# A change to a kernel

A Trainium2 kernel in Tile. Each change is traced through the code before it is run; then its result is given, and at the end why.

## The inputs

From the reference program:

~~~python
D_MODEL = 1024
BATCH = 1
SEQ = 2048
DEPTH = 1
DEC_BATCH = 8
DEC_SEQ = 4
PAST_LEN = 16384
PAGE_SIZE = 128
D_MIX = D_MODEL
D_RWKV = D_MIX // 2
D_POOL = D_MIX - D_RWKV
HEAD_SIZE = 64
N_HEADS = D_RWKV // HEAD_SIZE
D_DECAY_LORA = 64
D_AAA_LORA = 64
POOL_WINDOWS = (2, 4, 8, 16)
N_POOL_GROUPS = len(POOL_WINDOWS)
POOL_GROUP = D_POOL // N_POOL_GROUPS
POOL_BUF = max(POOL_WINDOWS) - 1
D_SHIFT = 3 * D_RWKV + D_DECAY_LORA + D_AAA_LORA
D_IN = D_SHIFT + D_RWKV + 2 * D_POOL
NORM_EPS = 1e-6
GN_EPS = 64e-5
L2_EPS = 1e-12
kernel_name = "hymba_rwkv7_pool_decode_step"
_drawn_inputs = setup_inputs
def setup_inputs(seed: int = 0) -> dict:
    key = jax.random.key(seed)
    ks = jax.random.split(key, 24)
    n = jax.random.normal
    L = DEPTH
    return {
        "x_prompt": n(ks[0], (BATCH, SEQ, D_MODEL), jnp.float32),
        "x_sample": n(ks[1], (DEC_BATCH, DEC_SEQ, D_MODEL), jnp.float32),
        "state_shift": n(ks[2], (L, DEC_BATCH, D_SHIFT), jnp.float32),
        "state_wkv": 0.3 * n(ks[3], (L, DEC_BATCH, N_HEADS, HEAD_SIZE, HEAD_SIZE), jnp.float32),
        "state_pool": n(ks[4], (L, DEC_BATCH, POOL_BUF, D_POOL), jnp.float32),
        "norm_w": 1.0 + 0.05 * n(ks[5], (L, D_MODEL), jnp.float32),
        "w_in": n(ks[6], (L, D_MODEL, D_IN), jnp.float32) * D_MODEL ** -0.5,
        "mu_shift": jax.random.uniform(ks[7], (L, D_SHIFT), jnp.float32),
        "w_decay_b": 0.1 * n(ks[8], (L, D_DECAY_LORA, D_RWKV), jnp.float32) * D_DECAY_LORA ** -0.5,
        "w0": n(ks[9], (L, D_RWKV), jnp.float32),
        "w_aaa_b": 0.5 * n(ks[10], (L, D_AAA_LORA, D_RWKV), jnp.float32) * D_AAA_LORA ** -0.5,
        "a0": 0.1 * n(ks[11], (L, D_RWKV), jnp.float32),
        "k_k": 0.85 + 0.1 * n(ks[12], (L, D_RWKV), jnp.float32),
        "k_a": 1.0 + 0.1 * n(ks[13], (L, D_RWKV), jnp.float32),
        "r_k": 0.1 * n(ks[14], (L, N_HEADS, HEAD_SIZE), jnp.float32),
        "gn_w": 1.0 + 0.05 * n(ks[15], (L, D_RWKV), jnp.float32),
        "gn_b": 0.02 * n(ks[16], (L, D_RWKV), jnp.float32),
        "pool_w": n(ks[17], (L, N_POOL_GROUPS, POOL_GROUP, POOL_GROUP), jnp.float32) * POOL_GROUP ** -0.5,
        "pool_scale": 0.5 + 0.1 * n(ks[18], (L, D_POOL), jnp.float32),
        "w_out": n(ks[19], (L, D_MIX, D_MODEL), jnp.float32) * D_MIX ** -0.5,
        "norm_f": 1.0 + 0.05 * n(ks[20], (D_MODEL,), jnp.float32),
    }
def setup_inputs(seed=0):
    import zlib
    import numpy as np
    out = dict(_drawn_inputs(seed))
    spreads = {}
    factors = {'w_decay_b': 4.87, 'gn_w': 3.021, 'gn_b': 7.329}
    for name, (base, spread) in spreads.items():
        noise = np.random.default_rng([zlib.crc32(name.encode()), seed]).standard_normal(out[name].shape)
        drawn = base * np.exp(spread * noise) if base else spread * noise
        out[name] = __import__('jax').numpy.asarray(drawn.astype(out[name].dtype))
    for name, factor in factors.items():
        out[name] = (out[name] * factor).astype(out[name].dtype)
    return out
~~~

## The kernel

This version passes the check below. Parts that the changes do not touch are left out, as marked.

~~~python
import math
from contextlib import ExitStack
import concourse.bass as bass
import concourse.tile as tile
from concourse import mybir
from concourse.masks import make_identity
from concourse._compat import with_exitstack
F32 = mybir.dt.float32
F32R = mybir.dt.float32r
I32 = mybir.dt.int32
AF = mybir.ActivationFunctionType
ALU = mybir.AluOpType
P = 128
T = 2048
D = 1024
G = 512
NG = T // G
KC = D // P
NPAIR = 4
CH = 64
NCH = G // CH
# ... lines 22 to 25 left out
L2_EPS = 1e-12
WINS = (2, 4, 8, 16)
# ... lines 28 to 34 stand in the diff
    nc.vector.tensor_scalar(out=out.bitcast(I32), in0=out.bitcast(I32), scalar1=-1, scalar2=0x5F3759DF,
                            op0=ALU.mult, op1=ALU.add)
    for _ in range(iters):
        nc.vector.tensor_tensor(out=u, in0=out, in1=out, op=ALU.mult)
        nc.vector.scalar_tensor_tensor(out=u, in0=u, scalar=-0.5, in1=v, op0=ALU.mult, op1=ALU.mult)
        nc.vector.scalar_tensor_tensor(out=out, in0=u, scalar=1.5, in1=out, op0=ALU.add, op1=ALU.mult)
@with_exitstack
def tile_trunk(ctx, tc, xT, xtok, xsT, xstok, par, w_in, wlora, pool_w, w_out, norm_f, st_shift, st_wkv, st_pool,
               y_p, y_s, nsh_p, nwkv_p, npool_p, nsh_s, nwkv_s, npool_s):
    nc = tc.nc
    V, A, PE, GP = nc.vector, nc.scalar, nc.tensor, nc.gpsimd
    mult, add, sub = ALU.mult, ALU.add, ALU.subtract
    cp = ctx.enter_context(tc.tile_pool(name="cp", bufs=1))
    sb = ctx.enter_context(tc.tile_pool(name="sb", bufs=2))
    ps = ctx.enter_context(tc.tile_pool(name="ps", bufs=1, space=bass.MemoryType.PSUM))
    dr = ctx.enter_context(tc.tile_pool(name="dr", bufs=2, space=bass.MemoryType.DRAM))
    do = ctx.enter_context(tc.tile_pool(name="do", bufs=1, space=bass.MemoryType.DRAM))
    def bank(tag, name, bufs, shape=(P, 512)):
        return ps.tile(list(shape), F32, tag=tag, name=name, bufs=bufs)
    ident = cp.tile([P, P], F32, tag="ident", name="ident")
    make_identity(nc, ident)
    ones = cp.tile([P, P], F32, tag="ones", name="ones")
# ... lines 57 to 68 left out
    rmask = cp.tile([P, NCH, CH], F32, tag="rmask", name="rmask")
    GP.memset(rmask, 1.0)
    GP.memset(rmask[:, :, 0:1], 0.0)
    dmask = cp.tile([P, 8, 32], F32, tag="dmask", name="dmask")
# ... lines 73 to 76 left out
    cinv = cp.tile([P, 16], F32, tag="cinv", name="cinv")
    for t in range(16):
        GP.memset(cinv[:, t:t + 1], 1.0 / (t + 1))
    pr = cp.tile([P, NPAR], F32, tag="pr", name="pr")
    nc.sync.dma_start(pr, par)
    om = cp.tile([P, 13], F32, tag="om", name="om")
    V.tensor_scalar(out=om, in0=pr[:, MU:MU + 13], scalar1=-1.0, scalar2=1.0, op0=mult, op1=add)
    h0 = cp.tile([P, 8], F32, tag="h0", name="h0")
    V.tensor_scalar(out=h0, in0=pr[:, W0:W0 + 8], scalar1=0.5, scalar2=None, op0=mult)
    nkk = cp.tile([P, 4], F32, tag="nkk", name="nkk")
    V.tensor_scalar(out=nkk, in0=pr[:, KK:KK + 4], scalar1=-0.5, scalar2=None, op0=mult)
    hka = cp.tile([P, 4], F32, tag="hka", name="hka")
# ... lines 89 to 95 stand in the diff
    lwh = cp.tile([P, 2, 512], F32R, tag="lwh", name="lwh")
    A.activation(lwh[0:64, 0, :], lw[0:64], AF.Copy)
    A.activation(lwh[64:128, 0, :], lwx[64:128], AF.Copy)
    A.activation(lwh[0:64, 1, :], lwx[0:64], AF.Copy)
    A.activation(lwh[64:128, 1, :], lw[64:128], AF.Copy)
    lwl = cp.tile([P, 512], F32R, tag="lwl", name="lwl")
    V.tensor_tensor(out=lwl[0:64], in0=lw[0:64], in1=lwh[0:64, 0, :].bitcast(F32), op=sub)
    V.tensor_tensor(out=lwl[64:128], in0=lw[64:128], in1=lwh[64:128, 1, :].bitcast(F32), op=sub)
    pw = cp.tile([P, 4, P], F32, tag="pw", name="pw")
    nc.sync.dma_start(pw, pool_w)
    carry = cp.tile([P, 13], F32, tag="carry", name="carry")
    V.memset(carry, 0.0)
    pcarry = cp.tile([P, 4, 15], F32, tag="pcarry", name="pcarry")
    V.memset(pcarry, 0.0)
    sst = cp.tile([64, NPAIR, 2, CH], F32, tag="sst", name="sst")
    V.memset(sst, 0.0)
    lam2 = []
    for i in range(2):
        l = cp.tile([P, NCH, CH + 1], F32, tag=f"lam{i}", name=f"lam{i}")
        V.memset(l[:, :, 0:1], 1.0)
        lam2.append(l)
    o_d = do.tile([8, P, T], F32, tag="o_d", name="o_d")
    spr = cp.tile([P, NM, NS], F32, tag="spr", name="spr")
    sx = {}
    def sumsq_rstd(tiles, nm, n=P):
        k = len(tiles)
        ss = sb.tile([P, 4], F32, tag="ss", name=f"ss_{nm}")
# ... lines 123 to 125 left out
        V.tensor_scalar(out=ss[:n, :k], in0=ss[:n, :k], scalar1=1.0 / D, scalar2=NORM_EPS, op0=mult, op1=add)
        rs = sb.tile([P, 4], F32, tag="rs", name=f"rs_{nm}")
# ... lines 128 to 131 left out
        V.scalar_tensor_tensor(out=xn[:, :n], in0=x_kc, scalar=pr[:, NW + kc:NW + kc + 1], in1=rb, op0=mult, op1=mult)
        A.activation(hi, xn[:, :n], AF.Copy)
        V.tensor_tensor(out=lo, in0=xn[:, :n], in1=hi.bitcast(F32), op=sub)
# ... lines 135 to 141 left out
    def prep_x(g):
        tiles = []
        for i in range(4):
            t = sb.tile([P, D], F32, tag="xt", name=f"xt_{g}_{i}", bufs=2)
            nc.sync.dma_start(t, xtok[g * G + i * P:g * G + (i + 1) * P, :])
            tiles.append(t)
        rs = sumsq_rstd(tiles, f"g{g}")
        rb = bcast_rows(rs, 4, P, f"g{g}")
        xs = []
        for kc in range(KC):
            xr = sb.tile([P, 512], F32, tag="xr", name=f"xr_{g}_{kc}")
            nc.sync.dma_start(xr, xT[kc, :, g * G:(g + 1) * G])
            hi = sb.tile([P, 512], F32R, tag=f"xh{kc}", name=f"xh_{g}_{kc}", bufs=1)
            lo = sb.tile([P, 512], F32R, tag=f"xl{kc}", name=f"xl_{g}_{kc}", bufs=1)
            split_x(g, kc, xr, rb, 512, hi, lo, f"g{g}")
            xs.append((hi, lo))
        return xs
    def prep_sample():
        t = sb.tile([P, D], F32, tag="xt", name="xt_s", bufs=2)
        nc.sync.dma_start(t[:NS], xstok)
        rs = sumsq_rstd([t[:NS]], "s", NS)
        rb = bcast_rows(rs, 1, NS, "s")
        xr = sb.tile([P, KC, NS], F32, tag="xr", name="sxr")
        nc.sync.dma_start(xr, xsT)
        sx["h"] = cp.tile([P, KC, NS], F32R, tag="sxh", name="sxh")
        sx["l"] = cp.tile([P, KC, NS], F32R, tag="sxl", name="sxl")
        for kc in range(KC):
# ... lines 169 to 191 stand in the diff
        t1 = sb.tile([P, 512], F32, tag="t1", name=f"t1_{g}_{m}")
        A.activation(t1, pp, AF.Identity, scale=om[:, m:m + 1])
        o = sb.tile([P, 512], F32, tag=tag, name=f"{tag}_{g}_{m}", bufs=bufs)
        mu = pr[:, MU + m:MU + m + 1]
        V.scalar_tensor_tensor(out=o[:, 1:512], in0=pp[:, 0:511], scalar=mu, in1=t1[:, 1:512], op0=mult, op1=add)
        V.scalar_tensor_tensor(out=o[:, 0:1], in0=carry[:, m:m + 1], scalar=mu, in1=t1[:, 0:1], op0=mult, op1=add)
        V.tensor_copy(carry[:, m:m + 1], pp[:, 511:512])
        return o
    def lora_in(g, pp):
        xs = shift(g, 12, pp, "tmp", 3)
        sw = sb.tile([P, 512], F32R, tag="sw", name=f"sw_{g}", bufs=1)
        sa = sb.tile([P, 512], F32R, tag="sa", name=f"sa_{g}", bufs=1)
        th = sb.tile([P, 512], F32, tag="t1", name=f"lth_{g}")
        A.activation(th[0:64], xs[0:64], AF.Tanh)
        A.activation(sw[0:64], th[0:64], AF.Copy)
        V.tensor_tensor(out=sw[64:128], in0=th[0:64], in1=sw[0:64].bitcast(F32), op=sub)
        A.activation(sa[64:128], xs[64:128], AF.Copy)
        V.tensor_tensor(out=sa[0:64], in0=xs[64:128], in1=sa[64:128].bitcast(F32), op=sub)
        return sw, sa
    def lora_out(g, j, w, st):
        z = bank("mm", f"z_{g}_{j}_{w}", 2)
# ... lines 213 to 215 left out
        PE.matmul(z, lwl[r, c], st[r], start=False, stop=True)
        t = sb.tile([P, 512], F32, tag=f"th{w}", name=f"th{w}_{g}_{j}", bufs=1)
        A.activation(t, z, AF.Tanh, scale=0.5, bias=h0[:, 4 * w + j:4 * w + j + 1])
        return t
# ... lines 220 to 232 stand in the diff
        tha = lora_out(g, j, 1, sa)
        V.tensor_scalar(out=ths, in0=ths, scalar1=0.5, scalar2=0.5, op0=mult, op1=add)
        cs = sb.tile([P, 512], F32, tag="cs", name=f"cs_{nm}", bufs=1)
        V.tensor_tensor_scan(out=cs, data0=rmask.rearrange("p c t -> p (c t)"), data1=ths, initial=0.0,
                             op0=mult, op1=add)
        lam = lam2[(g * NPAIR + j) % 2]
        A.activation(lam[:, :, 1:], c3(cs), AF.Exp, scale=-DECAY_C)
        A.activation(cs, cs, AF.Exp, scale=DECAY_C)
        lc = sb.tile([P, 2, NCH], F32, tag="lc", name=f"lc_{nm}")
# ... lines 242 to 248 stand in the diff
        A.activation(kk2, k, AF.Square, scale=pr[:, KK + j:KK + j + 1])
        V.scalar_tensor_tensor(out=AR[:, 0, :, 0:64], in0=c3(k), scalar=pr[:, KK + j:KK + j + 1],
                               in1=lam[:, :, 0:CH], op0=mult, op1=mult)
        V.tensor_tensor(out=cs, in0=k, in1=cs, op=mult)
        ab = sb.tile([P, 512], F32, tag="tmp", name=f"ab_{nm}", bufs=3)
        A.activation(ab, tha, AF.Identity, scale=nkk[:, j:j + 1], bias=nkk[:, j:j + 1])
# ... lines 255 to 261 stand in the diff
        A.activation(sqs, sq, AF.Copy)
# ... lines 263 to 286 stand in the diff
                for c in range(2):
                    cc = 2 * c2 + c
                    PE.matmul(pa[:, h, c, :], BK[0:64, h, cc, :], AR[0:64, h, cc, :], start=True, stop=True)
            cr = slice(2 * c2, 2 * c2 + 2)
            A.activation(Aab[:, :, cr, :], pa[0:64, :, :, 0:64], AF.Copy)
            V.tensor_tensor(out=Arb[:, :, cr, :], in0=pa[0:64, :, :, 64:128],
# ... lines 293 to 313 stand in the diff
        X = sb.tile([P, 8, 32], F32, tag="X", name=f"X_{nm}", bufs=1)
        V.tensor_tensor(out=X, in0=dmask, in1=a2.unsqueeze(1).broadcast_to([P, 8, 32]), op=mult)
        for i in range(31):
            n, w = i // 4 + 1, 31 - i
            tm = sb.tile([P, 8, 32], F32, tag="Xt", name=f"Xt_{nm}_{i}")
# ... lines 319 to 346 stand in the diff
        Y = bank("py", f"Y_{nm}", 1, (P, NCH // 2, 2, 64))
        def stacks(c2):
            s = sb.tile([P, 2, 2, 2, 64], F32, tag="SV", name=f"SV_{nm}_{c2}")
            tr = bank("tr", f"trv_{nm}_{c2}", 1, (P, 4, 64))
            for c in range(2):
                cc = 2 * c2 + c
                PE.transpose(tr[0:64, 2 * c:2 * c + 2].rearrange("p h v -> p (h v)"),
                             v[:, cc * CH:(cc + 1) * CH], ident)
            A.activation(s[64:128].rearrange("p c h s v -> p (c h) s v"),
                         tr[0:64].unsqueeze(2).broadcast_to([64, 4, 2, 64]), AF.Copy)
            return s
        cur = stacks(0)
        A.activation(cur[0:64, 0, :, 0, :], sst[:, j], AF.Copy)
        for cc in range(NCH):
            c2, c = divmod(cc, 2)
            sv = cur[:, c]
            if cc == NCH - 1:
                dst = sst[:, j]
            elif c == 0:
                dst = cur[0:64, 1, :, 0, :]
            else:
                cur = stacks(c2 + 1)
                dst = cur[0:64, 0, :, 0, :]
            ch = bank("ch", f"ch_{nm}_{cc}", 1, (P, 4, 2, 64))
            for h in range(2):
# ... lines 372 to 380 stand in the diff
            V.tensor_tensor(out=sn, in0=ch[0:64, 2], in1=sv[0:64, :, 0, :], op=add)
            V.tensor_tensor(out=dst, in0=sn, in1=lc[0:64, :, cc:cc + 1].broadcast_to([64, 2, 64]), op=mult)
            yo = slice(64 * c, 64 * c + 64)
# ... lines 384 to 390 stand in the diff
            V.bn_stats(out=bs[:n, i, :], in_=Y[:, i, :])
        st = sb.tile([P, 4, 8], F32, tag="st", name=f"st_{nm}")
        mean, dif, var, rs = (st[:n, i, :k] for i in range(4))
        b = bs[:n, :k]
        V.tensor_tensor(out=mean, in0=b[:, :, 1], in1=b[:, :, 4], op=add)
        V.tensor_tensor(out=dif, in0=b[:, :, 1], in1=b[:, :, 4], op=sub)
        V.tensor_tensor(out=var, in0=b[:, :, 2], in1=b[:, :, 5], op=add)
        V.tensor_tensor(out=dif, in0=dif, in1=dif, op=mult)
        V.scalar_tensor_tensor(out=var, in0=dif, scalar=16.0, in1=var, op0=mult, op1=add)
# ... lines 400 to 412 stand in the diff
        o1 = sb.tile([P, 512], F32, tag="o1", name=f"o1_{nm}", bufs=1)
        V.scalar_tensor_tensor(out=o1, in0=tr, scalar=pr[:, GW + j:GW + j + 1], in1=u["bv"], op0=mult, op1=add)
        og = sb.tile([P, 512], F32, tag="og", name=f"og_{nm}")
        V.scalar_tensor_tensor(out=og, in0=o1, scalar=pr[:, GB + j:GB + j + 1], in1=u["sg"], op0=add, op1=mult)
        nc.sync.dma_start(o_d[j, :, g * G:(g + 1) * G], og)
    def pool_sums(gi, ext, n, mk):
        w = WINS[gi]
        src, lo, width = ext, 0, 1
        while width < w:
# ... lines 422 to 424 left out
            a = need - lo
            V.tensor_tensor(out=dst, in0=src[..., a:a + m], in1=src[..., a - width:a - width + m], op=add)
            src, lo, width = dst, need, 2 * width
        return src
# ... lines 429 to 435 stand in the diff
        V.tensor_copy(pcarry[:, i, :], ue[:, G:])
        cnt = [0]
        def mk(m):
            cnt[0] += 1
            t = sb.tile([P, 15 + G], F32, tag="tmp", name=f"us_{nm}_{cnt[0]}", bufs=3)
            return t[:, :m]
        tot = pool_sums(i, ue, G, mk)
        d = sb.tile([P, 512], F32, tag="o1", name=f"d_{nm}", bufs=1)
        if g == 0:
            V.tensor_scalar(out=tot[:, w - 1:], in0=tot[:, w - 1:], scalar1=1.0 / w, scalar2=None, op0=mult)
            V.tensor_tensor(out=tot[:, :w - 1], in0=tot[:, :w - 1], in1=cinv[:, :w - 1], op=mult)
            V.tensor_tensor(out=d, in0=tot, in1=ue[:, 15:], op=sub)
        else:
# ... lines 449 to 455 stand in the diff
    def b32(ap, k):
        return ap.unsqueeze(2).broadcast_to([P, k, NS])
    slabs = ["xn", "xn", "t1", "t1", "sw", "sa", "th0", "th1", "cs", "kps", "rps", "bv", "bv", "sg", "sg", "o1",
             "tmp", "tmp", "tmp", "og", "og"]
    one = ("sw", "sa", "th0", "th1", "cs", "kps", "rps", "o1")
    slab = {}
    def F(shape, nm):
        n = math.prod(shape[1:])
        if not slab or slab["at"] + n > 512:
            t = slabs.pop(0)
            slab["t"] = sb.tile([P, 512], F32, tag=t, name="slab_" + nm, bufs=1 if t in one else 3 if t == "tmp" else 2)
            slab["at"] = 0
        v = slab["t"][:shape[0], slab["at"]:slab["at"] + n]
        slab["at"] += n
        d = "abcd"[:len(shape) - 1]
# ... lines 471 to 477 stand in the diff
        for s in range(2):
# ... lines 479 to 484 left out
        GP.affine_select(out=bq, in_=bq, pattern=[[-ST, SB]], compare_op=ALU.is_ge, fill=0.0, base=0,
# ... lines 486 to 491 stand in the diff
        p13 = spr[:, 0:13, :]
# ... lines 493 to 495 left out
        nc.sync.dma_start(nsh_s, ss)
# ... lines 497 to 502 stand in the diff
        for w in range(2):
            z = bank("mm", f"s_z{w}", 2)
            rr = slice(64 * w, 64 * w + 64)
            for j in range(4):
                PE.matmul(z[:, j * NS:(j + 1) * NS], lw[rr, j * P:(j + 1) * P], lx[rr], start=True, stop=True)
            t = F([P, 4, NS], f"s_th{w}")
            o = W0 + 4 * w
            V.tensor_tensor(out=t, in0=z[:, :4 * NS].rearrange("p (j n) -> p j n", n=NS), in1=b32(pr[:, o:o + 4], 4),
# ... lines 511 to 518 stand in the diff
        cs = F([P, 4, NS], "s_cs")
        fl = lambda ap: ap.rearrange("p a b -> p (a b)")
        V.tensor_tensor_scan(out=fl(cs), data0=fl(rm), data1=fl(ths), initial=0.0, op0=mult, op1=add)
        lam = F([P, 4, SB, ST + 1], "s_lam")
# ... lines 523 to 531 stand in the diff
        kk = F([P, 4, NS], "s_kk")
        V.tensor_tensor(out=kk, in0=k, in1=b32(pr[:, KK:KK + 4], 4), op=mult)
        V.tensor_tensor(out=seq(AR[:, :, 0, :]), in0=seq(kk), in1=lam[:, :, :, 0:ST], op=mult)
        V.tensor_tensor(out=seq(AR[:, :, 1, :]), in0=seq(r), in1=lam[:, :, :, 1:], op=mult)
        V.tensor_tensor(out=kk, in0=kk, in1=kk, op=mult)
        V.tensor_tensor(out=cs, in0=k, in1=cs, op=mult)
        V.tensor_tensor(out=t, in0=tha, in1=b32(nkk, 4), op=mult)
        V.tensor_tensor(out=t, in0=t, in1=b32(nkk, 4), op=add)
        V.tensor_tensor(out=BK[:, :, 0, :], in0=cs, in1=t, op=mult)
# ... lines 541 to 546 stand in the diff
        bo = bank("mm", "s_bo", 2)
# ... lines 548 to 564 stand in the diff
            for j in range(4):
# ... lines 566 to 569 left out
            V.tensor_tensor(out=a, in0=pa[0:NS],
                            in1=bm.rearrange("p s b t -> p s (b t)").unsqueeze(1).broadcast_to([32, 8, 2, NS]),
# ... lines 572 to 577 stand in the diff
            PE.transpose(tr[0:NS, j * P:(j + 1) * P], v[:, j, :], ident)
        A.activation(vt.rearrange("p h v -> p (h v)"), tr[0:NS], AF.Copy)
        bt = F([64, 8, 64], "s_bt")
        tr = bank("tr", "s_trb", 1, (P, 8, 64))
        for j in range(4):
# ... lines 583 to 588 stand in the diff
            nc.sync.dma_start(s0, st_wkv[:, hd])
# ... lines 590 to 599 stand in the diff
            PE.matmul(pp[0:NS, hd, :], Ak[:, hd, 0, :], vt[:, hd, :], start=False, stop=True)
        d64 = dd.unsqueeze(2).broadcast_to([32, 8, 64])
        P0 = F([32, 8, 64], "s_P0")
        A.activation(P0, pp[0:NS], AF.Copy)
# ... lines 604 to 619 stand in the diff
            V.tensor_tensor(out=rh[0:32], in0=sa[:, hd:hd + 1, :].broadcast_to([32, SB, 64]), in1=bq3, op=mult)
            V.tensor_tensor(out=rh[32:64], in0=vt[:, hd:hd + 1, :].broadcast_to([32, SB, 64]), in1=bq3, op=mult)
            un = bank("mm", f"s_un{hd}", 2, (P, SB, 64))
# ... lines 623 to 625 left out
            V.tensor_tensor(out=s0, in0=un[0:64], in1=s0, op=add)
# ... lines 627 to 632 stand in the diff
        tr = bank("tr", "s_try", 1)
        for j in range(4):
            PE.transpose(tr[:, j * NS:(j + 1) * NS], yn[:, 2 * j:2 * j + 2, :].rearrange("p h v -> p (h v)"),
                         ident[0:NS, 0:NS])
        o4 = og[:, 0:4, :]
        V.tensor_tensor(out=o4, in0=tr[:, :4 * NS].rearrange("p (j n) -> p j n", n=NS), in1=b32(pr[:, GW:GW + 4], 4),
# ... lines 639 to 644 stand in the diff
        for i, ue in enumerate(ues):
# ... lines 646 to 649 left out
        po = bank("mm", "s_po", 2)
        for i in range(4):
            c = [0]
            def mk(m):
                c[0] += 1
                return sb.tile([P, SB, 20], F32, tag="pc", name=f"s_us_{i}_{c[0]}")[:, :, :m]
            ue = ues[i // 2][:, i % 2]
# ... lines 657 to 677 stand in the diff
                raw = sb.tile([P, 512], F32, tag="xr", name=f"wo_{c}_{n}")
                nc.sync.dma_start(raw, w_out[c, :, n * 512:(n + 1) * 512])
                if n == 0:
                    hi = sb.tile([P, 512], F32R, tag=f"xh{c}", name=f"woh_{c}", bufs=1)
                    lo = sb.tile([P, 512], F32R, tag=f"xl{c}", name=f"wol_{c}", bufs=1)
                else:
                    hi, lo = spots[2 * c], spots[2 * c + 1]
                A.activation(hi, raw, AF.Copy)
                V.tensor_tensor(out=lo, in0=raw, in1=hi.bitcast(F32), op=sub)
                out[c, n] = (hi, lo)
        return out
    def out_tile(o, res, dst, n, wo, nm):
        hi = sb.tile([P, KC, P], F32R, tag="wh", name=f"oh_{nm}")
        lo = sb.tile([P, KC, P], F32R, tag="wl", name=f"ol_{nm}")
        A.activation(hi[:, :, :n], o, AF.Copy, scale=0.5)
        V.scalar_tensor_tensor(out=lo[:, :, :n], in0=o, scalar=0.5, in1=hi[:, :, :n].bitcast(F32), op0=mult, op1=sub)
        x = sb.tile([P, D], F32, tag="xt", name=f"xo_{nm}", bufs=2)
        nc.sync.dma_start(x[:n], res)
        for f in range(2):
            pp = bank("pp", f"po_{nm}_{f}", 2)
            for c in range(8):
                wh, wl = wo[c, f]
# ... lines 700 to 731 stand in the diff
    import concourse.bacc as bacc
    from concourse.bass_utils import run_bass_kernel_spmd
    a = lambda v: np.asarray(v)
    c = np.ascontiguousarray
    xp = a(x_prompt).reshape(T, D)
    xs = a(x_sample).reshape(NS, D)
    vecs = [mu_shift, norm_w, w0, a0, k_k, k_a, r_k, gn_w, gn_b, pool_scale]
    par = c(np.concatenate([a(v).reshape(-1, P) for v in vecs], 0).T)
    wd, wa = a(w_decay_b)[0], a(w_aaa_b)[0]
    ins = {
        "xT": c(xp.T).reshape(KC, P, T),
        "xtok": c(xp),
        "xsT": c(xs.reshape(NS, KC, P).transpose(2, 1, 0)),
        "xstok": c(xs),
        "par": par,
        "w_in": c(a(w_in)[0].reshape(KC, P, NM, P).transpose(2, 1, 0, 3)),
        "wlora": c(np.stack([np.concatenate([wd, wa], 0), np.concatenate([wa, wd], 0)])),
# ... lines 749 to 755 left out
    outs = {
# ... lines 757 to 777 left out
~~~

## The check

Each version is built for the chip and then run in the instruction-level simulator with its race detector on. The run must end, and the outputs must be finite and agree with the reference within bounds. A version can fail by a data race, a semaphore race, a deadlock, NaN or inf, wrong values, a read of memory that it has not written, or a refusal by the build. The simulator fills memory that was never written with NaN and refuses most reads of bytes that still belong to an earlier tile. Tile gives a tile its slot at its first write; tiles of one tag take their slots in the order in which the code first writes them, while other ready work may be reordered; a deadlock over slots is found when the kernel is built. The race detector takes semaphore waits and drains, with what follows from them, as order. Queue order serves between TensorE's matmuls and transposes, except in the row-tile case below; on another engine it does not order a compute instruction's write after an earlier compute instruction's read, whatever the distance. It also counts as data races, when nothing orders them, two engines on one PSUM bank and 32-partition quadrant, reads included; two matmuls from different row tiles of one tiling mode into one bank and quadrant; and two Pool instructions in which different Q7 cores both read or both write the same 16 partitions, the cores being counted from each operand's start partition. A wait on an engine's compute instruction covers its earlier compute instructions. Most reads of SBUF or PSUM bytes last written under another tensor's name are refused, padding included.

## Change 1, to the kernel above

~~~diff
--- before.py
+++ after.py
@@ -28,7 +28,7 @@
 SB, ST = 8, 4
 NS = SB * ST
 MU, NW, W0, A0, KK, KA, RK, GW, GB, PSC, NPAR = 0, 13, 21, 25, 29, 33, 37, 41, 45, 49, 53
-def rsqrt_newton(nc, pool, out, v, shape, nm, iters=4):
+def rsqrt_newton(nc, pool, out, v, shape, nm, iters=3):
     u = pool.tile(shape, F32, tag="nwt", name=f"nwt_{nm}", bufs=2)
     nc.vector.tensor_scalar(out=out.bitcast(I32), in0=v.bitcast(I32), scalar1=1, scalar2=None,
                             op0=ALU.logical_shift_right)
@@ -89,7 +89,7 @@
     V.tensor_scalar(out=hka, in0=pr[:, KA:KA + 4], scalar1=0.5, scalar2=None, op0=mult)
     oka = cp.tile([P, 4], F32, tag="oka", name="oka")
     V.tensor_scalar(out=oka, in0=pr[:, KA:KA + 4], scalar1=-0.5, scalar2=1.0, op0=mult, op1=add)
-    lw = cp.tile([P, 512], F32, tag="lw", name="lw")
+    lw = sb.tile([P, 512], F32, tag="t1", name="lw")
     nc.sync.dma_start(lw, wlora[0])
     lwx = sb.tile([P, 512], F32, tag="t1", name="lwx")
     nc.sync.dma_start(lwx, wlora[1])
@@ -169,23 +169,28 @@
             split_x(-1, kc, xr[:, kc, :], rb[:, :NS], NS, sx["h"][:, kc, :], sx["l"][:, kc, :], "s")
     def proj(g, m, xs):
         raw = sb.tile([P, KC, P], F32, tag="wr", name=f"wr_{g}_{m}")
-        nc.sync.dma_start(raw, w_in[m])
+        nc.gpsimd.dma_start(raw, w_in[m])
         hi = sb.tile([P, KC, P], F32R, tag="wh", name=f"wh_{g}_{m}")
         lo = sb.tile([P, KC, P], F32R, tag="wl", name=f"wl_{g}_{m}")
         A.activation(hi, raw, AF.Copy)
         V.tensor_tensor(out=lo, in0=raw, in1=hi.bitcast(F32), op=sub)
         pp = bank("pp", f"pp_{g}_{m}", 2)
+        last = g == NG - 1
+        sp = bank("mm", f"sp_{m}", 2) if last else None
         for kc in range(KC):
             xh, xl = xs[kc]
-            PE.matmul(pp, hi[:, kc, :], xh, start=(kc == 0), stop=False)
+            first, end = kc == 0, kc == KC - 1
+            PE.matmul(pp, hi[:, kc, :], xh, start=first, stop=False)
+            if last:
+                PE.matmul(sp[:, :NS], hi[:, kc, :], sx["h"][:, kc, :], start=first, stop=False)
+                PE.matmul(sp[:, :NS], hi[:, kc, :], sx["l"][:, kc, :], start=False, stop=False)
             PE.matmul(pp, hi[:, kc, :], xl, start=False, stop=False)
-            PE.matmul(pp, lo[:, kc, :], xh, start=False, stop=(kc == KC - 1))
-        if g == NG - 1:
-            sp = bank("mm", f"sp_{m}", 2)
-            for kc in range(KC):
-                PE.matmul(sp[:, :NS], hi[:, kc, :], sx["h"][:, kc, :], start=(kc == 0), stop=False)
-                PE.matmul(sp[:, :NS], hi[:, kc, :], sx["l"][:, kc, :], start=False, stop=False)
-                PE.matmul(sp[:, :NS], lo[:, kc, :], sx["h"][:, kc, :], start=False, stop=(kc == KC - 1))
+            PE.matmul(pp, lo[:, kc, :], xh, start=False, stop=end)
+            if last:
+                PE.matmul(sp[:, :NS], lo[:, kc, :], sx["h"][:, kc, :], start=False, stop=end)
+            if kc % 2:
+                yield
+        if last:
             A.activation(spr[:, m, :], sp[:, :NS], AF.Copy)
         return pp
     def shift(g, m, pp, tag, bufs=2):
@@ -220,13 +225,30 @@
     def gate(g, m, pp, tag):
         t1 = sb.tile([P, 512], F32, tag="t1", name=f"gt_{g}_{m}")
         A.activation(t1, pp, AF.Tanh, scale=0.5)
-        sg = sb.tile([P, 512], F32, tag=tag, name=f"{tag}_{g}_{m}")
+        sg = sb.tile([P, 512], F32, tag=tag, name=f"{tag}_{g}_{m}", bufs=2 if tag == "sg" else 1)
         V.scalar_tensor_tensor(out=sg, in0=t1, scalar=1.0, in1=pp, op0=add, op1=mult)
         return sg
     def c3(ap):
         return ap.rearrange("p (c t) -> p c t", t=CH)
-    def pair_front(g, j, xs, lst):
-        u = {}
+    lanes = {"prod": [], "solve": [], "chain": []}
+    def step(lane, n=1):
+        q = lanes[lane]
+        for _ in range(n):
+            if not q:
+                return
+            try:
+                next(q[0])
+            except StopIteration:
+                q.pop(0)
+    def drain(lane):
+        while lanes[lane]:
+            step(lane)
+    def run(gen):
+        for i, _ in enumerate(gen):
+            step("prod")
+            step("solve")
+            step("chain", 1 + i % 2)
+    def pair_front(g, j, xs, lst, u):
         nm = f"{g}_{j}"
         sw, sa = lst
         ths = lora_out(g, j, 0, sw)
@@ -242,7 +264,7 @@
         for h in range(2):
             A.activation(lc[0:64, h, :], lam[64 * h:64 * h + 64, :, CH], AF.Copy)
         u["lc"] = lc
-        k = shift(g, 4 + j, proj(g, 4 + j, xs), "kps", 1)
+        k = shift(g, 4 + j, (yield from proj(g, 4 + j, xs)), "kps", 1)
         AR = sb.tile([P, 2, NCH, P], F32, tag="AR", name=f"AR_{nm}")
         BK = sb.tile([P, 2, NCH, P], F32, tag="BK", name=f"BK_{nm}", bufs=1)
         kk2 = sb.tile([P, 512], F32, tag="tmp", name=f"kk2_{nm}", bufs=3)
@@ -255,7 +277,7 @@
         V.tensor_tensor(out=BK[:, 0, :, 0:64], in0=c3(cs), in1=c3(ab), op=mult)
         A.activation(tha, tha, AF.Identity, scale=hka[:, j:j + 1], bias=oka[:, j:j + 1])
         V.tensor_tensor(out=BK[:, 0, :, 64:128], in0=c3(cs), in1=c3(tha), op=mult)
-        nc.gpsimd.dma_start(BK[0:64, 1], BK[64:128, 0])
+        nc.sync.dma_start(BK[0:64, 1], BK[64:128, 0])
         sq = bank("mm", f"sq_{nm}", 2)
         PE.matmul(sq, bones, kk2, start=True, stop=True)
         sqs = sb.tile([P, 512], F32, tag="tmp", name=f"sqs_{nm}", bufs=3)
@@ -263,24 +285,32 @@
         dS = dr.tile([2, 2, NCH, 32], F32, tag="dS", name=f"dS_{nm}")
         for h in range(2):
             for b in range(2):
-                nc.gpsimd.dma_start(dS[b, h:h + 1],
+                nc.sync.dma_start(dS[b, h:h + 1],
                                     sqs[64 * h:64 * h + 1].rearrange("p (c b t) -> p b c t", b=2, t=32)[:, b])
-        r = shift(g, j, proj(g, j, xs), "rps", 1)
+        r = shift(g, j, (yield from proj(g, j, xs)), "rps", 1)
         V.tensor_tensor(out=AR[:, 0, :, 64:128], in0=c3(r), in1=lam[:, :, 1:], op=mult)
-        nc.gpsimd.dma_start(AR[0:64, 1], AR[64:128, 0])
+        nc.sync.dma_start(AR[0:64, 1], AR[64:128, 0])
         prod = sb.tile([P, 512], F32, tag="tmp", name=f"prod_{nm}", bufs=3)
         V.scalar_tensor_tensor(out=c3(prod), in0=AR[:, 0, :, 64:128], scalar=pr[:, RK + j:RK + j + 1],
                                in1=BK[:, 0, :, 64:128], op0=mult, op1=mult)
+        u.update(AR=AR, BK=BK, dS=dS)
+        lanes["prod"].append(products(g, j, u))
+        v = shift(g, 8 + j, (yield from proj(g, 8 + j, xs)), "vps", 2)
+        u["v"] = v
         bo = bank("mm", f"bo_{nm}", 2)
         PE.matmul(bo, bones, prod, start=True, stop=True)
-        v = shift(g, 8 + j, proj(g, 8 + j, xs), "vps", 2)
-        u["v"] = v
         bv = sb.tile([P, 512], F32, tag="bv", name=f"bv_{nm}")
         V.tensor_tensor(out=bv, in0=bo, in1=v, op=mult)
         u["bv"] = bv
-        Arb = sb.tile([64, 2, NCH, 64], F32, tag="Arb", name=f"Arb_{nm}", bufs=1)
+        u["sg"] = gate(g, 13 + j, (yield from proj(g, 13 + j, xs)), "sg")
+    def products(g, j, u):
+        nm = f"{g}_{j}"
+        AR, BK = u["AR"], u["BK"]
+        for _ in range(2):
+            yield
+        Arb = sb.tile([64, 2, NCH, 64], F32, tag="Arb", name=f"Arb_{nm}")
         Aab = sb.tile([64, 2, NCH, 64], F32, tag="Aab", name=f"Aab_{nm}", bufs=1)
-        BKt = sb.tile([P, 2, NCH, 64], F32, tag="BKt", name=f"BKt_{nm}", bufs=1)
+        BKt = sb.tile([P, 2, NCH, 64], F32, tag="BKt", name=f"BKt_{nm}")
         for c2 in range(NCH // 2):
             pa = bank("pa", f"pa_{nm}_{c2}", 1, (P, 2, 2, P))
             for h in range(2):
@@ -293,21 +323,29 @@
                             in1=amask[0:64, 64:128].unsqueeze(1).unsqueeze(1).broadcast_to([64, 2, 2, 64]), op=mult)
             V.tensor_tensor(out=AR[64:128, :, cr, :], in0=pa[64:128],
                             in1=amask[64:128, :].unsqueeze(1).unsqueeze(1).broadcast_to([64, 2, 2, P]), op=mult)
+            yield
         for h in range(2):
             tr = bank("tr", f"trb_{nm}_{h}", 1, (P, NCH, 64))
             for c in range(NCH):
                 PE.transpose(tr[:, c, :], BK[0:64, h, c, :], ident[0:64, 0:64])
             A.activation(BKt[:, h], tr, AF.Copy)
-        u.update(AR=AR, Arb=Arb, BKt=BKt)
+            yield
+        u.update(Arb=Arb, BKt=BKt, Aab=Aab)
+        lanes["solve"].append(solve(g, j, u))
+    def solve(g, j, u):
+        nm = f"{g}_{j}"
+        Aab, dS = u["Aab"], u["dS"]
         dA = dr.tile([2, 16, 32, 32], F32, tag="dA", name=f"dA_{nm}")
         aab3 = Aab.rearrange("i h c t -> i (h c) t")
         for b in range(2):
-            nc.gpsimd.dma_start(dA[b].rearrange("p i t -> i p t"), aab3[32 * b:32 * b + 32, :, 32 * b:32 * b + 32])
+            nc.sync.dma_start(dA[b].rearrange("p i t -> i p t"), aab3[32 * b:32 * b + 32, :, 32 * b:32 * b + 32])
         L = sb.tile([P, 32, 32], F32, tag="L", name=f"L_{nm}", bufs=1)
         a2 = sb.tile([P, 32], F32, tag="a2", name=f"a2_{nm}")
         for q in range(4):
-            nc.gpsimd.dma_start(a2[32 * q:32 * q + 32], dS.rearrange("b h c t -> (b h c) t"))
-            nc.gpsimd.dma_start(L[32 * q:32 * q + 32], dA.rearrange("b p i t -> (b p) i t"))
+            nc.sync.dma_start(a2[32 * q:32 * q + 32], dS.rearrange("b h c t -> (b h c) t"))
+            nc.sync.dma_start(L[32 * q:32 * q + 32], dA.rearrange("b p i t -> (b p) i t"))
+        for _ in range(4):
+            yield
         V.tensor_scalar(out=a2, in0=a2, scalar1=L2_EPS, scalar2=None, op0=add)
         V.reciprocal(a2, a2)
         V.tensor_tensor(out=L, in0=L, in1=a2.unsqueeze(1).broadcast_to([P, 32, 32]), op=mult)
@@ -319,28 +357,33 @@
             V.tensor_tensor(out=tm[:, :n, :w], in0=X[:, :n, i:i + 1].broadcast_to([P, n, w]),
                             in1=L[:, i:i + 1, i + 1:].broadcast_to([P, n, w]), op=mult)
             V.tensor_tensor(out=X[:, :n, i + 1:], in0=X[:, :n, i + 1:], in1=tm[:, :n, :w], op=add)
+            if i % 2:
+                yield
         dX = dr.tile([2, 16, 8, 4, 32], F32, tag="dX", name=f"dX_{nm}")
         for q in range(4):
-            nc.gpsimd.dma_start(dX.rearrange("b p m q t -> q (b p) m t")[q], X[32 * q:32 * q + 32])
+            nc.sync.dma_start(dX.rearrange("b p m q t -> q (b p) m t")[q], X[32 * q:32 * q + 32])
         TT = sb.tile([64, 16, 64], F32, tag="TT", name=f"TT_{nm}", bufs=1)
         GP.memset(TT[32:64, :, 0:32], 0.0)
         for b in range(2):
-            nc.gpsimd.dma_start(TT[32 * b:32 * b + 32, :, 32 * b:32 * b + 32],
+            nc.sync.dma_start(TT[32 * b:32 * b + 32, :, 32 * b:32 * b + 32],
                                 dX[b].rearrange("p m q t -> (m q) p t"))
+        for _ in range(5):
+            yield
         T11 = sb.tile([32, 16, 32], F32, tag="tmp", name=f"T11_{nm}", bufs=3)
         V.transpose(T11, TT[0:32, :, 0:32])
+        yield
         q1 = bank("mm", f"q1_{nm}", 2, (P, 16, 32))
         for p in range(16):
             PE.matmul(q1[32:64, p, :], aab3[0:32, p, 32:64], T11[:, p, :], start=True, stop=True)
         qs = sb.tile([64, 16, 32], F32, tag="tmp", name=f"qs_{nm}", bufs=3)
         A.activation(qs[32:64], q1[32:64], AF.Copy)
+        yield
         q2 = bank("mm", f"q2_{nm}", 2, (P, 16, 32))
         for p in range(16):
             PE.matmul(q2[0:32, p, :], qs[32:64, p, :], TT[32:64, p, 32:64], start=True, stop=True)
         A.activation(TT[0:32, :, 32:64], q2[0:32], AF.Copy)
         u["TT"] = TT
-        u["sg"] = gate(g, 13 + j, proj(g, 13 + j, xs), "sg")
-        return u
+        lanes["chain"].append(pair_chain(g, j, u))
     def pair_chain(g, j, u):
         nm = f"{g}_{j}"
         AR, Arb, BKt, TT, lc, v = u["AR"], u["Arb"], u["BKt"], u["TT"], u["lc"], u["v"]
@@ -372,9 +415,11 @@
                 PE.matmul(ch[0:64, 0, h, :], AR[:, h, cc, 0:64], sv[:, h, 0, :], start=True, stop=True)
             pc = sb.tile([64, 2, 64], F32, tag="pc", name=f"pc_{nm}_{cc}")
             A.activation(pc, ch[0:64, 0], AF.Copy)
+            yield
             for h in range(2):
                 PE.matmul(ch[0:64, 1, h, :], TT[:, h * NCH + cc, :], pc[:, h, :], start=True, stop=True)
-            V.tensor_copy(sv[0:64, :, 1, :], ch[0:64, 1])
+            A.activation(sv[0:64, :, 1, :], ch[0:64, 1], AF.Copy)
+            yield
             for h in range(2):
                 PE.matmul(ch[0:64, 2, h, :], BKt[:, h, cc, :], sv[:, h, 1, :], start=True, stop=True)
             sn = sb.tile([64, 2, 64], F32, tag="sn", name=f"sn_{nm}_{cc}")
@@ -384,7 +429,8 @@
             for h in range(2):
                 PE.matmul(Y[yo, c2, h, :], AR[:, h, cc, 64:128], sv[:, h, 0, :], start=True, stop=False)
                 PE.matmul(Y[yo, c2, h, :], Arb[:, h, cc, :], sv[0:64, h, 1, :], start=False, stop=True)
-        return Y
+            yield
+        yield from pair_back(g, j, u, Y)
     def group_norm(Y, yn, n, k, nm):
         bs = sb.tile([P, 8, 6], F32, tag="bs", name=f"bs_{nm}")
         for i in range(k):
@@ -400,13 +446,14 @@
         V.tensor_scalar(out=var, in0=var, scalar1=1.0 / 64, scalar2=GN_EPS, op0=mult, op1=add)
         V.tensor_scalar(out=mean, in0=mean, scalar1=0.5, scalar2=None, op0=mult)
         rsqrt_newton(nc, sb, rs, var, [n, k], nm)
-        for i in range(k):
-            V.tensor_scalar(out=yn[:, i, :], in0=Y[:, i, :], scalar1=mean[:, i:i + 1], scalar2=rs[:, i:i + 1],
-                            op0=sub, op1=mult)
+        V.tensor_tensor(out=yn, in0=Y, in1=mean.unsqueeze(2).broadcast_to([n, k, 64]), op=sub)
+        V.tensor_tensor(out=yn, in0=yn, in1=rs.unsqueeze(2).broadcast_to([n, k, 64]), op=mult)
     def pair_back(g, j, u, Y):
         nm = f"{g}_{j}"
         yn = sb.tile([P, 8, 64], F32, tag="tmp", name=f"yn_{nm}", bufs=3)
         group_norm(Y.rearrange("p a h v -> p (a h) v"), yn, P, 8, nm)
+        for _ in range(3):
+            yield
         tr = bank("tr", f"try_{nm}", 1)
         for i in range(4):
             PE.transpose(tr[:, i * P:(i + 1) * P], yn[:, 2 * i:2 * i + 2, :].rearrange("p h v -> p (h v)"), ident)
@@ -429,7 +476,7 @@
     def pool_group(g, i, xs):
         nm = f"{g}_{i}"
         w = WINS[i]
-        pp = proj(g, 17 + i, xs)
+        pp = yield from proj(g, 17 + i, xs)
         ue = sb.tile([P, 15 + G], F32, tag="ue", name=f"ue_{nm}", bufs=1)
         V.tensor_copy(ue[:, 0:15], pcarry[:, i, :])
         A.activation(ue[:, 15:], pp, AF.Copy)
@@ -449,7 +496,7 @@
             V.scalar_tensor_tensor(out=d, in0=tot, scalar=1.0 / w, in1=ue[:, 15:], op0=mult, op1=sub)
         po = bank("mm", f"po_{nm}", 2)
         PE.matmul(po, pw[:, i, :], d, start=True, stop=True)
-        sg = gate(g, 21 + i, proj(g, 21 + i, xs), "sg")
+        sg = gate(g, 21 + i, (yield from proj(g, 21 + i, xs)), "th0")
         og = sb.tile([P, 512], F32, tag="og", name=f"ogp_{nm}")
         V.scalar_tensor_tensor(out=og, in0=po, scalar=pr[:, PSC + i:PSC + i + 1], in1=sg, op0=mult, op1=mult)
         nc.sync.dma_start(o_d[4 + i, :, g * G:(g + 1) * G], og)
@@ -471,7 +518,7 @@
         if len(shape) == 2:
             return v
         return v.rearrange(f"p ({' '.join(d)}) -> p {' '.join(d)}", **{x: y for x, y in zip(d, shape[1:])})
-    def sample():
+    def sample(ret):
         seq = lambda ap: ap.rearrange("p m (b t) -> p m b t", t=ST)
         bm = F([32, 2, SB, ST], "s_bm")
         GP.memset(bm, 1.0)
@@ -486,6 +533,7 @@
                          channel_multiplier=1)
         GP.affine_select(out=bq, in_=bq, pattern=[[ST, SB]], compare_op=ALU.is_ge, fill=0.0, base=ST - 1,
                          channel_multiplier=-1)
+        yield
         pv = F([P, 13, NS], "s_pv")
         ss = F([P, 13, SB], "s_ss")
         nc.sync.dma_start(ss, st_shift)
@@ -497,6 +545,8 @@
         V.tensor_tensor(out=pv, in0=pv, in1=p13, op=sub)
         V.tensor_tensor(out=pv, in0=pv, in1=b32(pr[:, MU:MU + 13], 13), op=mult)
         V.tensor_tensor(out=pv, in0=pv, in1=p13, op=add)
+        lw = sb.tile([P, 512], F32, tag="TT", name="s_lw", bufs=1)
+        nc.sync.dma_start(lw, wlora[0])
         r, k, v, lx = pv[:, 0:4, :], pv[:, 4:8, :], pv[:, 8:12, :], pv[:, 12, :]
         A.activation(lx[0:64], lx[0:64], AF.Tanh)
         th = []
@@ -511,8 +561,10 @@
                             op=add)
             A.activation(t, t, AF.Tanh, scale=0.5)
             th.append(t)
+        yield
         ths, tha = th
         V.tensor_scalar(out=ths, in0=ths, scalar1=0.5, scalar2=0.5, op0=mult, op1=add)
+        yield
         rm = F([P, 4 * SB, ST], "s_rm")
         GP.memset(rm, 1.0)
         GP.memset(rm[:, :, 0:1], 0.0)
@@ -523,9 +575,11 @@
         V.memset(lam, 1.0)
         A.activation(lam[:, :, :, 1:], seq(cs), AF.Exp, scale=-DECAY_C)
         A.activation(cs, cs, AF.Exp, scale=DECAY_C)
+        yield
         lc = F([64, 4, 2, SB], "s_lc")
         for h in range(2):
             A.activation(lc[:, :, h, :], lam[64 * h:64 * h + 64, :, :, ST], AF.Copy)
+        yield
         AR = F([P, 4, 2, NS], "s_AR")
         BK = F([P, 4, 2, NS], "s_BK")
         t = F([P, 4, NS], "s_t")
@@ -541,6 +595,7 @@
         V.tensor_tensor(out=t, in0=tha, in1=b32(hka, 4), op=mult)
         V.tensor_tensor(out=t, in0=t, in1=b32(oka, 4), op=add)
         V.tensor_tensor(out=BK[:, :, 1, :], in0=cs, in1=t, op=mult)
+        yield
         pd = F([P, 4, NS], "s_pd")
         V.tensor_tensor(out=pd, in0=AR[:, :, 1, :], in1=BK[:, :, 1, :], op=mult)
         V.tensor_tensor(out=pd, in0=pd, in1=b32(pr[:, RK:RK + 4], 4), op=mult)
@@ -548,17 +603,20 @@
         PE.matmul(bo[:, :4 * NS], bones, fl(pd), start=True, stop=True)
         bv = F([P, 4, NS], "s_bv")
         V.tensor_tensor(out=bv, in0=bo[:, :4 * NS].rearrange("p (j n) -> p j n", n=NS), in1=v, op=mult)
+        yield
         A2 = F([64, 4, 2, 2, NS], "s_A2")
         B2 = F([64, 4, 2, 2, NS], "s_B2")
         for h in range(2):
             A.activation(A2[:, :, h], AR[64 * h:64 * h + 64], AF.Copy)
             A.activation(B2[:, :, h], BK[64 * h:64 * h + 64], AF.Copy)
+        yield
         dn = bank("mm", "s_dn", 2)
         for j in range(4):
             PE.matmul(dn[0:NS, 2 * j:2 * j + 2], kk[:, j, :], bones[:, 0:128:64], start=True, stop=True)
         dd = F([32, 8], "s_dd")
         V.tensor_scalar(out=dd, in0=dn[0:NS, 0:8], scalar1=L2_EPS, scalar2=None, op0=add)
         V.reciprocal(dd, dd)
+        yield
         am = []
         for s, nm in ((0, "s_Ab"), (1, "s_Ak")):
             pa = bank("mm", nm + "p", 2, (P, 8, 2, NS))
@@ -572,6 +630,7 @@
                             op=mult)
             am.append(a)
         Ab, Ak = am
+        yield
         vt = F([32, 8, 64], "s_vt")
         tr = bank("tr", "s_trv", 1)
         for j in range(4):
@@ -583,6 +642,7 @@
             for h in range(2):
                 PE.transpose(tr[0:64, 2 * j + h, :], B2[:, j, h].rearrange("p a n -> p (a n)"), ident[0:64, 0:64])
         A.activation(bt, tr[0:64], AF.Copy)
+        yield
         p1 = bank("mm", "s_p1", 2, (P, 8, SB, 2, ST))
         for hd in range(8):
             s0 = sb.tile([64, SB, 64], F32, tag="SV", name=f"s_s0_{hd}")
@@ -590,10 +650,12 @@
             for b in range(SB):
                 PE.matmul(p1[0:64, hd, b], s0[:, b, :], A2[:, hd // 2, hd % 2, :, b * ST:(b + 1) * ST],
                           start=True, stop=True)
+        yield
         p1s = F([64, 8, 2, SB, ST], "s_p1s")
         for i in range(2):
             A.activation(p1s[:, :, i], p1[0:64, :, :, i, :], AF.Copy)
         p1m = p1s.rearrange("p h a b t -> p h a (b t)")
+        yield
         pp = bank("pa", "s_pp", 1, (P, 8, 64))
         for hd in range(8):
             PE.matmul(pp[0:NS, hd, :], p1m[:, hd, 0, :], ident[0:64, 0:64], start=True, stop=False)
@@ -604,16 +666,19 @@
         sa = F([32, 8, 64], "s_sa")
         V.tensor_tensor(out=sa, in0=P0, in1=d64, op=mult)
         for it in range(ST - 1):
+            yield
             x = bank("ch", f"s_it{it}", 1, (P, 8, 64))
             for hd in range(8):
                 PE.matmul(x[0:NS, hd, :], Ab[:, hd, 0, :], sa[:, hd, :], start=True, stop=True)
             V.tensor_tensor(out=sa, in0=x[0:NS], in1=P0, op=add)
             V.tensor_tensor(out=sa, in0=sa, in1=d64, op=mult)
+        yield
         Y = bank("py", "s_Y", 1, (P, 8, 64))
         for hd in range(8):
             PE.matmul(Y[0:NS, hd, :], p1m[:, hd, 1, :], ident[0:64, 0:64], start=True, stop=False)
             PE.matmul(Y[0:NS, hd, :], Ak[:, hd, 1, :], vt[:, hd, :], start=False, stop=False)
             PE.matmul(Y[0:NS, hd, :], Ab[:, hd, 1, :], sa[:, hd, :], start=False, stop=True)
+        yield
         bq3 = bq.unsqueeze(2).broadcast_to([32, SB, 64])
         for hd in range(8):
             rh = sb.tile([64, SB, 64], F32, tag="vps", name=f"s_rh_{hd}")
@@ -627,6 +692,8 @@
             V.tensor_tensor(out=s0, in0=s0, in1=lc[:, hd // 2, hd % 2, :].unsqueeze(2).broadcast_to([64, SB, 64]),
                             op=mult)
             nc.sync.dma_start(nwkv_s[:, hd], s0)
+            yield
+        yield
         og = F([P, 8, NS], "s_og")
         yn = F([32, 8, 64], "s_yn")
         group_norm(Y[0:NS], yn, NS, 8, "s")
@@ -639,6 +706,7 @@
                         op=mult)
         V.tensor_tensor(out=o4, in0=o4, in1=b32(pr[:, GB:GB + 4], 4), op=add)
         V.tensor_tensor(out=o4, in0=o4, in1=bv, op=add)
+        yield
         ues = [F([P, 2, SB, 15 + ST], f"s_ue{i}") for i in range(2)]
         pst = F([P, 4, SB, 15], "s_ps")
         nc.sync.dma_start(pst, st_pool)
@@ -657,21 +725,24 @@
             tot = pool_sums(i, ue, ST, mk)
             d = sb.tile([P, SB, ST], F32, tag="sn", name=f"s_d_{i}")
             V.scalar_tensor_tensor(out=d, in0=tot, scalar=1.0 / WINS[i], in1=ue[:, :, 15:], op0=mult, op1=sub)
+            yield
             PE.matmul(po[:, i * NS:(i + 1) * NS], pw[:, i, :], d.rearrange("p b t -> p (b t)"), start=True, stop=True)
         V.tensor_tensor(out=og[:, 4:8, :], in0=po[:, :4 * NS].rearrange("p (j n) -> p j n", n=NS),
                         in1=b32(pr[:, PSC:PSC + 4], 4), op=mult)
+        yield
         sg = F([P, 8, NS], "s_sg")
         for o, m in ((0, 13), (4, 21)):
             A.activation(sg[:, o:o + 4, :], spr[:, m:m + 4, :], AF.Tanh, scale=0.5)
             V.scalar_tensor_tensor(out=sg[:, o:o + 4, :], in0=sg[:, o:o + 4, :], scalar=1.0, in1=spr[:, m:m + 4, :],
                                    op0=add, op1=mult)
         V.tensor_tensor(out=og, in0=og, in1=sg, op=mult)
-        return og
+        ret["s"] = og
+        yield
     def load_wout():
         out = {}
         spare = [sb.tile([P, 4, 512], F32R, tag="AR", name=f"wo1_{i}") for i in range(2)]
         spare += [sb.tile([P, 4, 512], F32R, tag="BK", name="wo1_2", bufs=1)]
-        spare += [sb.tile([P, 2, 512], F32R, tag=t, name="wo1_" + t, bufs=1) for t in ("BKt", "Arb")]
+        spare += [sb.tile([P, 2, 512], F32R, tag="BKt", name=f"wo1_b{i}") for i in range(2)]
         spots = [t[:, i, :] for t in spare for i in range(t.shape[1])]
         for n in range(2):
             for c in range(8):
@@ -700,32 +771,41 @@
                 PE.matmul(pp[:n], hi[:, c, :n], wh, start=(c == 0), stop=False)
                 PE.matmul(pp[:n], hi[:, c, :n], wl, start=False, stop=False)
                 PE.matmul(pp[:n], lo[:, c, :n], wh, start=False, stop=(c == 7))
+                if c % 2:
+                    yield
             V.tensor_tensor(out=x[:n, f * 512:(f + 1) * 512], in0=pp[:n], in1=x[:n, f * 512:(f + 1) * 512], op=add)
         rs = sumsq_rstd([x[:n]], nm, n)
         V.scalar_tensor_tensor(out=x[:n], in0=x[:n], scalar=rs[:n, 0:1], in1=nf[:n], op0=mult, op1=mult)
         nc.sync.dma_start(dst, x[:n])
-    for g in range(NG):
-        xs = prep_x(g)
-        if g == NG - 1:
-            prep_sample()
-        lst = lora_in(g, proj(g, 12, xs))
-        for j in range(NPAIR):
-            u = pair_front(g, j, xs, lst)
-            Y = pair_chain(g, j, u)
-            pair_back(g, j, u, Y)
-            pool_group(g, j, xs)
+    def main():
+        for g in range(NG):
+            xs = prep_x(g)
+            if g == NG - 1:
+                prep_sample()
+            lst = lora_in(g, (yield from proj(g, 12, xs)))
+            for j in range(NPAIR):
+                yield from pair_front(g, j, xs, lst, {})
+                yield from pool_group(g, j, xs)
+    run(main())
+    drain("prod")
+    drain("solve")
+    drain("chain")
     nc.sync.dma_start(nsh_p, carry)
     nc.sync.dma_start(nwkv_p, sst)
     nc.sync.dma_start(npool_p, pcarry)
     nf = sb.tile([P, D], F32, tag="L", name="nf", bufs=1)
     nc.sync.dma_start(nf, norm_f.partition_broadcast(P))
     wo = load_wout()
-    for i in range(T // P):
-        o = sb.tile([P, KC, P], F32, tag="wr", name=f"oi_{i}")
-        nc.sync.dma_start(o, o_d[:, :, i * P:(i + 1) * P].rearrange("c p t -> p c t"))
-        out_tile(o, xtok[i * P:(i + 1) * P, :], y_p[i * P:(i + 1) * P, :], P, wo, f"o{i}")
-    og = sample()
-    out_tile(og, xstok, y_s, NS, wo, "os")
+    og = {}
+    def outs():
+        for i in range(T // P):
+            o = sb.tile([P, KC, P], F32, tag="wr", name=f"oi_{i}")
+            nc.sync.dma_start(o, o_d[:, :, i * P:(i + 1) * P].rearrange("c p t -> p c t"))
+            yield from out_tile(o, xtok[i * P:(i + 1) * P, :], y_p[i * P:(i + 1) * P, :], P, wo, f"o{i}")
+        drain("chain")
+        yield from out_tile(og["s"], xstok, y_s, NS, wo, "os")
+    lanes["chain"].append(sample(og))
+    run(outs())
 def kernel(x_prompt, x_sample, state_shift, state_wkv, state_pool, norm_w, w_in, mu_shift, w_decay_b, w0, w_aaa_b, a0,
            k_k, k_a, r_k, gn_w, gn_b, pool_w, pool_scale, w_out, norm_f):
     import numpy as np
~~~

### Trace

1. Hunks in order.
- `rsqrt_newton` defaults to `iters=3`.
- `lw` moves from pool `cp` to `sb` tag "t1" (two slots, shared with `lwx`).
- `proj` becomes a generator with a Pool-queue load. It yields at `kc` 1, 3, 5, 7, and in the last group it opens `sp` (tag "mm") beside `pp`.
- `gate` gets a bufs rule. Lanes "prod", "solve", "chain" and `run` are added.
- `pair_front` is split into `products` and `solve`. Several DMAs move to SP. "Arb" and "BKt" go from one slot to two; "AR" stays at two; "Aab" and "TT" stay at one.
- `pair_chain` yields three times per chunk, then runs `pair_back`. One copy moves to ScalarE.
- `group_norm` normalises with two broadcast `tensor_tensor`.
- `pool_group` puts its gate in tag "th0".
- `sample` becomes a generator and reloads `s_lw` into tag "TT".
- `load_wout` uses two "BKt" tiles. The output loop runs with `sample` in the chain lane.

2. Newton with three steps. The magic-constant guess is off by a few percent. The error e goes to about 1.5e², so 3.5e-2, 1.8e-3, 5e-6, then about 4e-11, below fp32 rounding. Three steps suffice.

3. `lw` in "t1". `lw` and `lwx` fill both slots. The printed readers are the `lwh` activations and the two `lwl` subtractions. The later reader `PE.matmul(z..., lw[rr, ...], lx[rr])` is in `sample`, where the local `lw` is now `s_lw`, written by `nc.sync.dma_start(lw, wlora[0])` first. The name and bytes agree. Closed.

4. `group_norm`. `yn` is [n, k, 64], and `mean` and `rs` are [n, k] broadcast to [n, k, 64]. Only `Y` lies in PSUM, so each instruction has at most one PSUM tensor input. Legal.

5. PSUM groups in `proj`. `pp` and `sp` interleave, each with its own `start=first`. The Trainium skill's PSUM page says a `first_mm` clears the bits of its bank and quadrants. `pp` and `sp` are separate tiles with separate banks, so neither clears the other. Could "mm" starve in the last group? `po` is open over the gate projection while `sp` holds the second slot. A `q1` from the solve lane would wait, but the remaining projection matmuls need no further "mm" slot, so `sp` is released by its copy to `spr`. No cycle there.

6. Are dictionary keys present in time? `chain` reads `u["bv"]` and `u["sg"]`. `products` is queued before the v projection and needs nine steps to end. The v and gate projections give eight, after which "sg" is set. `solve` and `chain` come later still. Closed.

7. The interleaving now needs counting, because a two-slot tag is reused by pair p while pair p-2 may still be unread. Number `run` iterations t = 1, 2, ...
- A group takes 4 yields for `proj(g, 12, xs)`, then 24 per pair (k, r, v, gate, pool, pool gate). With s the yields before pair p: s(0)=4, s(1)=28, s(3)=76, s(4)=104, s(7)=176, s(15)=376.
- `products` is appended after yield s+8. Steps s+9 and s+10 idle, s+11 to s+14 do the four `c2` trips, s+15 writes `trb` for h=0, s+16 for h=1, and s+17 appends `solve`.
- `solve` costs 4 + 15 (odd i from 1 to 29) + 5 + 1 + 1 = 26 yields, hence 27 steps, at one step per iteration.

8. So `solve` is slower than the 24-iteration pair. Its start is the larger of s+17 and the previous start + 27: pair 0 at 21, pair 1 at 48 (against 45), pair 2 at 75, pair 3 at 102, pair 4 at 129 (against 121), pair 5 at 156. In general it starts at 21+27p and ends at 47+27p, where the chain is appended. The four extra yields of a group do not recover the lag: pair 15 starts at 426 although s+17 is 393.

9. Chain of pair 5 (g=1, j=1) begins at t=182. The step count is `1 + i % 2` with i = t-1, so even t gives two. Cumulative steps: 182: 2, 183: 3, 184: 5, 185: 6, 186: 8, 187: 9, 188: 11, 189: 12, 190: 14, 191: 15, 192: 17. Chunk cc begins at step 3cc+1. `cur = stacks(c2 + 1)` runs at odd cc, so at steps 4, 10, 16. The last one, `trv_1_1_3`, is traced at t=192, in the chain part.

10. Products of pair 7 (g=1, j=3): s=176, so `trb_1_3_0` is traced at t=191 and `trb_1_3_1` at t=192, in the prod part. `run` calls `step("prod")` before `step("chain", ...)`. Hence both `trb` tiles precede `trv_1_1_3` in tag "tr", which has one buffer.

11. Does `trb_1_3_0` get released? Its reader is `A.activation(BKt[:, h], tr, AF.Copy)`, the first write of `BKt_1_3`. Tag "BKt" has two slots, held by pairs 5 and 6. Pair 6's chain begins only at t=209. Pair 5's tile is read by `PE.matmul(ch[0:64, 2, h, :], BKt[:, h, cc, :], sv[:, h, 1, :], ...)` for cc up to 7. Chunks 6 and 7 take `sv` from `cur`, which the stack `trv_1_1_3` fills.

12. The circle closes: the copy to `BKt_1_3` waits for release of `BKt_1_1`; that waits for chunks 6 and 7 of pair 5; those wait for `trv_1_1_3`; that must be first written after the two `trb` tiles in the single "tr" slot; and their release waits for the copy. Could reordering break it? First writes of one tag keep code order, and every other edge is a data dependence. A free "tr" slot cannot help, since bufs is 1.

13. Check with a later pair, in case the parity count is off by one. Pair 15: `trb` at t=391, while pair 13's chain starts only at 47+351=398. Both "BKt" slots (pairs 13 and 14) are then held by chains whose every `stacks` comes after `trb_3_3_0`. The same cycle appears without any fine margin. "AR", also two slots, is in a similar squeeze: pair 15's is first written just after t=380, with pair 13 unread.

14. The remaining places. SP now carries the DRAM round trips (`dS`, `dA`, `dX`); these are tile-tracked, so their waits are generated. The "TT" and "BKt" reuse in `sample` and `load_wout` comes after `drain("chain")`. The "Arb" and "BKt" growth is 8 KiB against 2 KiB saved; the full space total cannot be formed from the printed lines.

15. Weighing. Steps 2 to 6 close. The slot cycle of steps 10 to 13 follows from fixed trace order, holds on every schedule, and is met when slots are assigned, before any simulated data access. The forecast is a deadlock found at build, through tags "tr" and "BKt".

Verdict before the run: it deadlocks (chance of passing: 7 in 100).

### Result

The version deadlocked.

~~~text
DeadlockException: Deadlock detected!
Tile ss_s_8245 (needed by I-8247, InstActivation from kernel.py::125) is waiting for a slot of tag 'ss' of pool 'sb' (bufs=2); all of that tag's slots are held by ss_g2_5367, ss_g3_8143.
Tile xo_o1_12875 (needed by I-12876, InstDMACopy from kernel.py::766) is waiting for a slot of tag 'xt' of pool 'sb' (bufs=2); all of that tag's slots are held by xo_o0_12598, xt_s_8243.
Tile xr_2_2_5419 (needed by I-5420, InstDMACopy from kernel.py::153) is waiting for a slot of tag 'xr' of pool 'sb' (bufs=2); all of that tag's slots are held by xr_2_0_5403, xr_2_1_5411.
Tile TT_1_2_5500 (needed by I-5501, InstMemset from kernel.py::366) is waiting for a slot of tag 'TT' of pool 'sb' (bufs=1); all of that tag's slots are held by TT_1_1_4668.
Tile ue_2_0_6090 (needed by I-6091, InstTensorCopy from kernel.py::481) is waiting for a slot of tag 'ue' of pool 'sb' (bufs=1); all of that tag's slots are held by ue_1_3_5230.
Tile lc_1_3_4700 (needed by I-4701, InstActivation from kernel.py::265) is waiting for a slot of tag 'lc' of pool 'sb' (bufs=2); all of that tag's slots are held by lc_1_1_3376, lc_1_2_4010.
Tile AR_1_3_4742 (needed by I-4746, InstTensorScalarPtr from kernel.py::272) is waiting for a slot of tag 'AR' of pool 'sb' (bufs=2); all of that tag's slots are held by AR_1_1_3468, AR_1_2_4126.
Tile vps_1_11_4999 (needed by I-5000, InstTensorScalarPtr from kernel.py::201) is waiting for a slot of tag 'vps' of pool 'sb' (bufs=2); all of that tag's slots are held by vps_1_10_4353, vps_1_9_3713.
Tile BKt_1_3_4935 (needed by I-5086, InstActivation from kernel.py::331) is waiting for a slot of tag 'BKt' of pool 'sb' (bufs=2); all of that tag's slots are held by BKt_1_1_3659, BKt_1_2_4299.
Tile trb_1_3_1_5108 (needed by I-5109, InstMatmult from kernel.py::330) is waiting for a slot of tag 'tr' of pool 'ps' (bufs=1); all of that tag's slots are held by trb_1_3_0_5077.
[cut]
~~~

## Trying a fix

Steps 8 to 12 found it: 27 solve steps against 24 iterations per pair leave BKt_1_1 unread, so BKt_1_3 waits while trb_1_3_0 holds "tr". The cut message agrees. A repair must bound the solve lag; yielding every fourth row does, with no larger buffers.

~~~diff
--- before.py
+++ after.py
@@ -358,5 +358,5 @@
                             in1=L[:, i:i + 1, i + 1:].broadcast_to([P, n, w]), op=mult)
             V.tensor_tensor(out=X[:, :n, i + 1:], in0=X[:, :n, i + 1:], in1=tm[:, :n, :w], op=add)
-            if i % 2:
+            if i % 4 == 3:
                 yield
         dX = dr.tile([2, 16, 8, 4, 32], F32, tag="dX", name=f"dX_{nm}")
~~~

Seven row yields make solve 19 steps: start s+17, chain from s+35, last chunk at s+50. The next-but-one pair writes AR in iteration s+53 and its "trb" tiles at s+63, so both find released slots, in every group. The next TT comes at s+52. Only "lc" is asked for one iteration early, at s+49, and nothing the chain needs follows it. Open risks are left-out scratch tags while sample slabs overlap the output loop, and total space. Chance of passing: 77 in 100.

The patched version passed the check.

The run confirms that the slot cycle is gone and that no fault the check can see lay behind it; the patched version was not run on a chip. The patch cures the fault for the check and adds no wait. It gives up fine interleaving of the row loop: seven yields instead of fifteen. The forecast's "its "trb" tiles at s+63" holds for the first; the second falls at s+64. Its "The next TT comes at s+52" and "Only "lc" is asked for one iteration early" fail for pair 14: there s is 352 and `main` ends at iteration 400, which is s+48. `drain("solve")` then writes `TT_3_3` ahead of pair 14's chunk 7 in the code. That early request closes no circle, because chunk 7 takes new tiles only of tags "ch", "pc" and "sn", and none of these stands behind `TT_3_3`. A second `step("solve")` in some iterations of `run` would be another place. No run tested a single hunk alone.

## Why change 1 failed

The deciding rule is the check's: tiles of one tag are first written in code order. A reader that frees an old tile must therefore not need a slot whose turn comes only behind tiles that cannot be placed or freed until that same release.

Before the change, the main loop wrote `pair_chain` and `pair_back` whole before the next `pair_front`. Every reader of a pair's tiles thus stood in the code ahead of the next pair's first writes, and no lane could fall behind.

On a chip. The build stops while the instructions are being ordered, so no program exists and nothing reaches a chip.

The trace in hindsight. Steps 7 to 12 decided it, and their counts for pairs 5 and 7 hold when recounted.

One figure in step 8 is false: `main` yields only s(15)+24 = 400 times, so no iteration 426 exists, and pair 15's `solve` starts in `drain("solve")` after `run` has ended. The verdict does not rest on that figure.

Step 13's squeeze on "AR" also appears in the message, as `AR_1_3` waiting on `AR_1_1` and `AR_1_2`; the shorter `solve` of the patched version removes it too. Its pair 15 case was not run as a case of its own. The pass supports steps 2 to 6 for the lines that the patched version shares, the three Newton steps and the "mm" slots included. Step 3 saw only the printed readers of `lw`, and step 14 left the space total open; the patched version builds.

To carry over. When a sequential loop is split into lanes that are stepped in turn, count each lane's steps per trip. Where a newer tile of a shared tag comes in the code before the last readers of the oldest one, check what those readers still need: no slot, directly or through their inputs, may come behind tiles that cannot be placed or freed until the oldest tile is released.
